# A change to a kernel

A Trainium2 kernel in raw Bass. Each change is traced through the code before it is run; then its result is given, and at the end why.

## The inputs

From the reference program:

~~~python
D_MODEL = 1024
BATCH = 1
SEQ = 512
DEPTH = 1
D_A = D_MODEL
K_A = 3
D_B = D_MODEL
K_B = 31
N_MEM = 256
N_HEADS = 4
HEAD_DIM = D_MODEL // N_HEADS
D_ATT = N_HEADS * HEAD_DIM
N_BRANCH = 3
D_FF = 2816
K_F = 3
EPS = 1e-6
IN_SPLITS = (3 * D_A, 3 * D_A + 2 * D_B, 3 * D_A + 2 * D_B + D_ATT)
D_IN = 3 * D_A + 2 * D_B + D_ATT + N_BRANCH * D_MODEL
N_MIXERS = 4
NEG = -1e30
BIG = 1e30
T5_BUCKETS = 32
T5_MAX_DIST = 128
ATTN_HEADS = 16
HEAD_DIM_2 = D_MODEL // ATTN_HEADS
KV_HEADS = 4
GQA = ATTN_HEADS // KV_HEADS
Q_BLOCK = 128
SWA_WINDOW = 128
RWKV_HEAD = 64
RWKV_HEADS = D_MODEL // RWKV_HEAD
RWKV_LORA_W = 64
RWKV_LORA_A = 64
RWKV_GN_EPS = 64e-5
NSA_CMP_LEN = 32
NSA_CMP_STRIDE = 16
NSA_CMP_HIDDEN = 128
NSA_SEL_LEN = 64
NSA_TOPK = 16
NSA_WINDOW = 512
NSA_SEL_QCHUNK = 64
LRU_WIDTH = 1280
LRU_BLOCKS = 16
LRU_BLOCK = LRU_WIDTH // LRU_BLOCKS
LRU_C = 8.0
CONV_WIDTH = 4
_drawn_inputs = setup_inputs
def setup_inputs(seed=0):
    out = dict(first_inputs(seed))
    for name, value in second_inputs(seed + 1).items():
        if name != "x":
            out[name + "_2"] = value
    return out
def setup_inputs(seed=0):
    import zlib
    import numpy as np
    out = dict(_drawn_inputs(seed))
    spreads = {}
    factors = {'norm_mix_g': 2.859,
     'norm_mem_g': 8.0,
     'b_gate': 8.0,
     'conv_b_bias': 4.177,
     'ln_b_g': 7.733,
     'ln_b_b': 8.0,
     'norm_ffn_g': 4.333,
     'norm_final_g': 2.913,
     'norm_g_2': 5.023,
     'a_sinks_2': 33.825}
    for name, (base, spread) in spreads.items():
        noise = np.random.default_rng([zlib.crc32(name.encode()), seed]).standard_normal(out[name].shape)
        drawn = base * np.exp(spread * noise) if base else spread * noise
        out[name] = __import__('jax').numpy.asarray(drawn.astype(out[name].dtype))
    for name, factor in factors.items():
        out[name] = (out[name] * factor).astype(out[name].dtype)
    return out
~~~

## The kernel

This version passes the check below. Parts that the changes do not touch are left out, as marked.

~~~python
from contextlib import ExitStack
import concourse.bass as bass
from concourse import mybir
F32 = mybir.dt.float32
F32R = mybir.dt.float32r
ALU = mybir.AluOpType
ACT = mybir.ActivationFunctionType
AX_X = mybir.AxisListType.X
P = 128
SEQ = 512
D = 1024
KT = D // P
MEM = 256
TAPS = 31
F_TILES = 22
HEADS_A, HEADS_B, KV_B = 4, 16, 4
WINDOW = 128
EPS = 1e-6
NEG = -1e30
UNIT = KT * P
SLOTS = 4
R_KV = 0
R_LONG = 4
R_Q = 8
R_SHORT = 10
R_MIX_A = 16
R_MIX_C = 20
R_MIX_B = 24
R_OUT = 28
R_UP = 30
R_DOWN = 41
R_QKV = 47
R_Z = 50
R_LAST = 52
ROUNDS = 54
DOWN_SKIPS = 4
X_TILES = (7, 8, 9, 10, 11, 12, 13, 14)
X_SQUARES = {1: (0, 1), 2: (2, 3), 3: (4, 5), 4: (6, 7)}
X_ROOT = 6
CONV_LONG = (5, 4)
CONV_Q = 4
CONV_SHORT = (6, 0, 2, 6, 0, 3)
CONV_A = (6, 5)
CONV_ENDS = 3
LN_MEAN = 4
LN_CENTRE = {5: (0, 1), 6: (2, 3), 7: (4, 5), 8: (6, 7)}
LN_TOTAL = 9
LN_ROOT = 10
LN_TILES = {11: (0, 1), 12: (2, 3), 13: (4, 5), 14: (6, 7)}
Z_BANK = 3
PARAMS = {}
# ... lines 52 to 57 left out
N_PARAMS = _at
N_MEM, N_X, N_LN, N_FFN, N_FINAL, N_LAST = range(6)
def build(nc, weights, x, mem, params, consts, table, onehot, out):
    with ExitStack() as ctx:
        base = 16512
        top = [0]
        def sb(name, shape, dt, kb=None):
            n = 4
            for v in shape[1:]:
                n *= v
            if kb is None:
                at = TEMPS + top[0]
                top[0] += (n + 31) // 32 * 32
            else:
                at = int(kb * 1024)
            return nc.alloc_sbuf_tensor_at(name, shape, dt, offset=base + at)
        TEMPS = 185 * 1024
        def sem(name):
            return ctx.enter_context(nc.semaphore(name))
        raw = [sb(f"w_raw{s}", [P, UNIT], F32, 4 * s) for s in range(SLOTS)]
        w_high = sb("w_high", [P, SLOTS, UNIT], F32R, 16)
        w_low = sb("w_low", [P, SLOTS, UNIT], F32R, 32)
# ... lines 80 to 82 left out
        x_in = sb("x_in", [P, KT, SEQ], F32, 97)
# ... lines 84 to 86 left out
        mem_high = sb("mem_high", [P, KT, MEM], F32R, 113)
        mem_low = sb("mem_low", [P, KT, MEM], F32R, 121)
# ... lines 89 to 93 left out
        mem_in = sb("mem_in", [P, KT, MEM], F32, 161)
        k_mem = sb("k_mem", [P, KT, MEM], F32, 161)
# ... lines 96 to 137 left out
        square = sb("square", [P, 2, SEQ], F32)
        sum_sq = sb("sum_sq", [P, SEQ], F32)
# ... lines 140 to 157 left out
        rstd_mem = gate[:, 0, 0:MEM]
        rstd2 = square[:, 0, :]
        probs_low = sb("probs_low", [P, 2, SEQ], F32R, square_at + 2)
        ones, ident = ones_sb[:, :], ident_sb[:, :]
        def col(name, j):
            return par[:, bass.ds(j + PARAMS[name], 1)]
        acc = ctx.enter_context(nc.psum_tensor("acc", [P, SLOTS, SEQ], F32))
        side = ctx.enter_context(nc.psum_tensor("side", [P, 4, SEQ], F32))
        strip_dram = nc.dram_tensor("strip_dram", [HEADS_B, 3 * P], F32, kind="Internal")
        rows_dram = nc.dram_tensor("rows_dram", [P, HEADS_B * 3 * P], F32, kind="Internal")
        landed = [sem(f"weights_landed{s}") for s in range(SLOTS)]
        weight_high = sem("weight_high")
        weight_low = sem("weight_low")
        unit_done = sem("unit_done")
        taken = [sem(f"result_taken{s}") for s in range(SLOTS)]
        x_landed = [sem(f"x_landed{i}") for i in range(2)]
        x_again = sem("x_again")
        mem_landed = [sem(f"mem_landed{i}") for i in range(2)]
        par_landed = sem("par_landed")
        consts_landed = sem("consts_landed")
        pads_set = sem("pads_set")
        squared = sem("squared")
        square_added = sem("square_added")
        sum_cleared = sem("sum_cleared")
# ... lines 182 to 185 left out
        rstd_ready = sem("rstd_ready")
        scaled = sem("scaled")
        act_high = sem("act_high")
        act_low = sem("act_low")
# ... lines 190 to 240 left out
        rstd_mem_kept = sem("rstd_mem_kept")
# ... lines 242 to 265 left out
        def uses(m, s):
            if not isinstance(m, int) or m < R_QKV:
                return m
            if m < R_LAST:
                return m - DOWN_SKIPS
            return R_Z - DOWN_SKIPS + m - R_LAST + (KT if s == Z_BANK else 0)
        def stats(norm, n):
            return (slice(4, 4 + n), 2) if norm == N_MEM else (slice(0, n), 3)
        def at_least(eng, s, n):
            if not isinstance(n, int) or n > 0:
                eng.wait_ge(s, n)
        def older(step):
            return sum(1 for t in range(step) if t % 8 >= 2)
        SILU_TILES = {2 * KT - 4: (0, 1, 2, 3, 4, 5), 2 * KT - 1: (6,)}
        GATE_TILES = {2 * KT - 2: (0, 1), 2 * KT - 1: (2, 3)}
        def take_window(act, it):
            p, n = it // 4, it % 4
            act.wait_ge(sw_pv, it + 1)
            act.activation(o2[:, 4 * p:4 * p + 4, n * P:(n + 1) * P],
                           acc[:, 2, :].rearrange("p (r c) -> p r c", r=4), ACT.Copy).then_inc(sw_out, 1)
        block = ctx.enter_context(nc.Block())
        @block.sync
        def _(sp):
            for s in range(2):
                sp.dma_start(raw[s][:, :], weights[s]).then_inc(landed[s], 16)
            for i in range(2):
                sp.dma_start(mem_in[:, 4 * i:4 * i + 4, :], mem[:, 4 * i:4 * i + 4, :]).then_inc(mem_landed[i], 16)
            for s in range(2, SLOTS):
                sp.dma_start(raw[s][:, :], weights[s]).then_inc(landed[s], 16)
            for i in range(2):
                sp.dma_start(x_in[:, 4 * i:4 * i + 4, :], x[:, 4 * i:4 * i + 4, :]).then_inc(x_landed[i], 16)
            with sp.Fori(1, ROUNDS) as m:
                for s in range(SLOTS):
                    sp.wait_ge(weight_low, 4 * m + (s - 3))
                    sp.dma_start(raw[s][:, :], weights[4 * m + s]).then_inc(landed[s], 16)
            for j in range(KT):
                sp.wait_ge(result_ready, j + 1)
                sp.dma_start(out[:, j, :], result[:, j, :]).then_inc(stored, 16)
            sp.wait_ge(stored, 16 * KT)
        @block.gpsimd
        def _(pool):
            pool.memset(long_u[:, :, 0:1], 0.0).then_inc(pads_set, 1)
            pool.memset(conv_sum, 0.0).then_inc(pads_set, 1)
            pool.memset(x_sum, 0.0).then_inc(pads_set, 1)
            pool.wait_ge(pads_set, 3)
            for k in range(KT):
                pool.wait_ge(squared, KT * N_X + k + 1)
                pool.wait_ge(square_added, KT * N_X + k)
                pool.tensor_tensor(x_sum, x_sum, square[:, k % 2, :], ALU.add)\
                    .then_inc(square_added, 1)
            pool.wait_ge(ln_low, KT)
            pool.dma_start(x1[:, :, :], x).then_inc(x_again, 16)
            pool.wait_ge(ffn_low, F_TILES)
            pool.dma_start(table_sb, table).then_inc(tables_landed, 16)
            pool.dma_start(onehot_sb, onehot[0:32, :]).then_inc(tables_landed, 16)
            pool.dma_start(neg_sb, onehot[32:48, :]).then_inc(tables_landed, 16)
            pool.wait_ge(strip_ready, 1)
            pool.dma_start(strip_dram[:, :], strip).then_inc(strip_stored, 16)
            pool.wait_ge(strip_stored, 16)
            row = HEADS_B * 3 * P
            pool.dma_start(rows_dram[:, :], bass.AP(strip_dram, 0, [[0, P], [1, row]])).then_inc(strip_stored, 16)
            pool.wait_ge(strip_stored, 32)
            toeplitz = bass.AP(rows_dram, P - 1, [[row - 1, P], [3 * P, HEADS_B], [1, 2 * P]])
            pool.wait_ge(unit_done, 4 * R_QKV)
            pool.dma_start(bias[:, :, :], toeplitz).then_inc(bias_landed, 16)
            pool.wait_ge(bias_landed, 16)
        @block.scalar
        def _(act):
            def round_high(m, s):
                if isinstance(m, int) and m >= ROUNDS:
                    return
                act.wait_ge(landed[s], 16 * m + 16)
                at_least(act, unit_done, 4 * m + (s - 3))
                act.activation(w_high[:, s, :], raw[s][:, :], ACT.Copy).then_inc(weight_high, 1)
            def ahead(m, s):
                round_high(m + (s + 2) // 4, (s + 2) % 4)
            def squares(norm, k, src, width, *waits):
                n = KT * norm + k
                for w in waits:
                    act.wait_ge(*w)
                at_least(act, square_added, n - 1)
                act.activation(square[:, k % 2, 0:width], src, ACT.Square).then_inc(squared, 1)
            def root(norm, n=SEQ // P):
                cols, _ = stats(norm, n)
                act.wait_ge(recip_done, norm + 1)
                act.activation(root_col[:, cols], stat_col[:, cols], ACT.Sqrt).then_inc(root_done, 1)
            def high_tiles(first, high, width):
                for k in range(KT):
                    act.wait_ge(scaled, first - KT + k + 1)
                    act.activation(high[:, k, :], part[:, k % 2, 0:width], ACT.Copy).then_inc(act_high, 1)
            def gate_of(m, half, bias_col=None):
                act.wait_ge(unit_done, 4 * m + (2 * half + 1))
                at_least(act, taken[2 * half + 1], m)
                act.activation(gate[:, half, :], acc[:, 2 * half, :], ACT.Sigmoid,
                               bias=0.0 if bias_col is None else bias_col).then_inc(taken[2 * half], 1)
            def x_high(k):
                act.wait_ge(scaled, k + 1)
                act.activation(h_high[:, k, :], part[:, k % 2, :], ACT.Copy).then_inc(act_high, 1)
            act.dma_start(par[:, :], params).then_inc(par_landed, 16)
            act.dma_start(ones, consts[:, 0:P]).then_inc(consts_landed, 16)
            act.dma_start(ident, consts[:, P:2 * P]).then_inc(consts_landed, 16)
            round_high(0, 0)
            round_high(0, 1)
            act.wait_ge(par_landed, 16)
            for k in range(KT):
                act.wait_ge(mem_landed[k // 4], 16)
                act.activation(mem_high[:, k, :], mem_in[:, k, :], ACT.Copy, scale=col("g_mem", k))\
                   .then_inc(act_high, 1)
            for m in range(R_KV, R_LONG):
                for s in range(SLOTS):
                    ahead(m, s)
                    if m == 0 and s == 0:
                        for k in range(KT):
                            squares(N_MEM, k, mem_in[:, k, :], MEM, (mem_landed[k // 4], 16))
                    if m == 0 and s == 2:
                        root(N_MEM, MEM // P)
                    for k in X_SQUARES.get(4 * m + s, ()):
                        squares(N_X, k, x_in[:, k, :], SEQ, (x_landed[k // 4], 16))
                    if m >= 2 and s % 2 == 1:
                        act.wait_ge(unit_done, 4 * m + s + 1)
                        at = 4 * P * (m - 2) + 2 * P * (s // 2)
                        for t in range(2):
                            act.activation(v_mem[:, t, at:at + 2 * P], acc[:, s - 1 + t, 0:2 * P], ACT.Copy,
                                           scale=root_col[:, 4 + t:5 + t]).then_inc(taken[s - 1 + t], 1)
                    if 4 * m + s == X_ROOT:
                        root(N_X)
                    if 4 * m + s - 1 in X_TILES:
                        x_high(X_TILES.index(4 * m + s - 1))
            for s in range(SLOTS):
                act.wait_ge(taken[s], 2)
            with act.Fori(R_LONG, R_Q) as m:
                for s in range(SLOTS):
                    ahead(m, s)
                    if s % 2 == 1:
                        gate_of(m, s // 2)
                        j = 2 * m + (s // 2 - 2 * R_LONG)
                        act.activation(k_high[:, j, :], k_mem[:, j, :], ACT.Copy).then_inc(key_high, 1)
            act.wait_ge(key_low, KT)
            for b in range(2):
                act.activation(v_high[:, b, :], v_mem[:, b, :], ACT.Copy).then_inc(value_high, 1)
            with act.Fori(R_Q, R_SHORT) as m:
                for s in range(SLOTS):
                    ahead(m, s)
                    act.wait_ge(unit_done, 4 * m + (s + 1))
                    act.activation(q_high[:, 4 * m + (s - 4 * R_Q), :], acc[:, s, :], ACT.Copy,
                                   scale=1.0 / 16).then_inc(query_high, 1)
            def attend(head, stage):
                if stage == 1:
# ... lines 414 to 419 left out
                if stage == 4:
                    act.wait_ge(probs_turned, head + 1)
                    at_least(act, pv_done, head)
                    for b in range(2):
                        act.activation(probs_high[:, b, :], side[:, 2 + b, :], ACT.Copy).then_inc(turned_high, 1)
                if stage == 0 and head:
                    head -= 1
# ... lines 427 to 448 left out
            def mix_round(m, first, branch, extra=None):
                for s in range(SLOTS):
                    ahead(m, s)
                    if s % 2 == 1:
                        gate_of(m, s // 2, col("gate_b", 2 * m + (s // 2 - 2 * first + KT * branch)))
                    if extra:
                        extra(m, s)
            def merge_high(m, s):
                if s % 2 == 1:
                    j = 2 * m + (s // 2 - 2 * R_MIX_B)
                    act.wait_ge(merge_done, j + (KT + 1))
                    act.activation(m_high[:, j, :], merged[:, j, :], ACT.Copy).then_inc(merged_high, 1)
# ... lines 461 to 479 left out
            def residual_round(m, first, norm, src, gained=False):
                for s in range(SLOTS):
                    ahead(m, s)
                    n = 4 * m + (s - 4 * first)
                    act.wait_ge(taken[s], uses(first, s) + 1 + (m - first))
                    at_least(act, square_added, n + (KT * norm - 1))
                    act.activation(square[:, s % 2, :], src[:, n, :], ACT.Square).then_inc(squared, 1)
                    if gained:
                        act.activation(xg_high[:, n, :], src[:, n, :], ACT.Copy, scale=col("g_ffn", n))\
                           .then_inc(gained_high, 1)
# ... lines 490 to 550 left out
            def exps(step):
                lo = 0 if step % 8 >= 2 else P
                pr, sm = sw_probs[step % 3], sw_small[step % 3]
                act.wait_ge(sw_minus, step + 1)
                act.wait_ge(sw_step, 6 * step + 6)
                for r in range(4):
                    act.activation(pr[:, r, lo:], pr[:, r, lo:], ACT.Exp, bias=sm[:, 0, r:r + 1],
                                   accum_out=sm[:, 1, r:r + 1]).then_inc(sw_exp, 1)
                act.activation(sm[:, 2, :], sm[:, 2, :], ACT.Exp).then_inc(sw_exp, 1)
            def gate_high(k):
                act.wait_ge(gated, k + 1)
                act.activation(o2_high[:, k, :], part[:, k % 2, :], ACT.Copy).then_inc(gated_high, 1)
            def silus(tiles):
                for k in tiles:
                    act.wait_ge(taken[Z_BANK], uses(R_Z, 0) + k + 1)
                    act.activation(z[:, k, :], z[:, k, :], ACT.Silu).then_inc(z_silu, 1)
# ... lines 567 to 603 left out
        def _(pe):
            def product(m, s, moving, width=SEQ, blocks=range(KT), bank=None, first=True, last=True,
                        used=None, ready=None, skip=0, ends=True):
                bank = s if bank is None else bank
                pe.wait_ge(weight_low, 4 * m + (s + 1))
                if first:
                    at_least(pe, taken[bank], uses(m, bank) if used is None else used)
                for b, k in enumerate(blocks):
                    if ready:
                        pe.wait_ge(ready[0], ready[1] + k + 1)
                    for w, v in ((w_high, 0), (w_high, 1), (w_low, 0)):
                        mm = pe.matmul(acc[:, bank, 0:width], w[:, s, (skip + b) * P:(skip + b + 1) * P],
                                       moving[v][:, k, :], start=first and b == 0 and w is w_high and v == 0,
                                       stop=last and b == len(blocks) - 1 and w is w_low)
                if ends:
                    mm.then_inc(unit_done, 1)
            def two(m, s, moving, ready, width=SEQ, between={}):
                for i in range(2):
                    pe.wait_ge(weight_low, 4 * m + (s + i + 1))
                    at_least(pe, taken[s + i], uses(m, s + i))
                for k in range(KT):
                    if k in between:
                        between[k]()
                    pe.wait_ge(ready[0], ready[1] + k + 1)
                    for i in range(2):
                        for w, v in ((w_high, 0), (w_high, 1), (w_low, 0)):
                            mm = pe.matmul(acc[:, s + i, 0:width], w[:, s + i, k * P:(k + 1) * P],
                                           moving[v][:, k, :], start=k == 0 and w is w_high and v == 0,
                                           stop=k == KT - 1 and w is w_low)
                        if k == KT - 1:
                            mm.then_inc(unit_done, 1)
            def rows(m, s, still, tiles, of=None):
                pe.wait_ge(weight_low, 4 * m + (s + 2))
                for i in range(2):
                    at_least(pe, taken[s + i], uses(m, s + i))
                half = tiles // 2
                for t in range(tiles) if of is None else of:
                    at = 2 * P * (t % half)
                    for k in range(KT):
                        for v, w in ((0, w_high), (0, w_low), (1, w_high)):
                            mm = pe.matmul(acc[:, s + t // half, at:at + 2 * P], still[v][:, k, t * P:(t + 1) * P],
                                           w[:, s:s + 2, k * P:(k + 1) * P], start=k == 0 and v == 0 and w is w_high,
                                           stop=k == KT - 1 and v == 1)
                if t == tiles - 1:
                    mm.then_inc(unit_done, 2)
            def total(norm, width):
                pe.wait_ge(square_added, KT * (norm + 1))
                bank = stats(norm, 1)[1]
                sums = x_sum if norm == N_X else sum_sq
                for t in range(width // P):
                    mm = pe.matmul(side[:, bank, t:t + 1], sums[:, t * P:(t + 1) * P], ones[:, 0:1],
                                   start=True, stop=True)
                mm.then_inc(stat_done, 1)
            def spread(norm, width):
                pe.wait_ge(root_done, norm + 1)
                cols, bank = stats(norm, width // P)
                for t in range(width // P):
                    mm = pe.matmul(side[:, bank, t * P:(t + 1) * P], root_col[:, cols][:, t:t + 1].broadcast_to((P, P)), ident,
                                   start=True, stop=True)
                mm.then_inc(rstd_ready, 1)
            h = (h_high, h_low)
            memory = (mem_high, mem_low)
            two(0, 0, memory, (act_low, 0), MEM)
            pe.wait_ge(consts_landed, 32)
            for i in range(2, 2 * SLOTS):
                product(i // 4, i % 4, memory, MEM)
                if i == 2:
                    total(N_MEM, MEM)
                if i == 3:
                    spread(N_MEM, MEM)
                if i == X_ROOT - 1:
                    total(N_X, SEQ)
                if i == X_ROOT:
                    spread(N_X, SEQ)
            for m in range(R_KV + 2, R_LONG):
                for s in (0, 2):
                    rows(m, s, memory, 2)
            two(R_LONG, 0, h, (act_low, KT))
            for s in range(2, SLOTS):
                product(R_LONG, s, h)
            with pe.Fori(R_LONG + 1, R_SHORT) as m:
                for s in range(SLOTS):
                    product(m, s, h)
            def attend(head, stage):
                if stage == 0:
# ... lines 689 to 692 left out
                    for t in range(4):
                        for d in range(2):
                            for query, key in ((q_high, k_high), (q_high, k_low), (q_low, k_high)):
                                mm = pe.matmul(side[:, t // 2, MEM * (t % 2):MEM * (t % 2) + MEM],
                                               query[:, 2 * head + d, t * P:(t + 1) * P], key[:, 2 * head + d, :],
                                               start=d == 0 and query is q_high and key is k_high,
                                               stop=d == 1 and query is q_low)
                    mm.then_inc(scores_done, 1)
                if stage == 3:
                    pe.wait_ge(probs_ready, 4 * head + 4)
                    at_least(pe, turned_low, 2 * head)
                    for t in range(4):
                        for b in range(2):
                            mm = pe.transpose(side[:, 2 + b, t * P:(t + 1) * P], probs[:, t, b * P:(b + 1) * P],
                                              ident)
                    mm.then_inc(probs_turned, 1)
                if stage == 5:
                    pe.wait_ge(value_low, 2)
                    pe.wait_ge(turned_low, 2 * head + 2)
                    for d in range(2):
                        for b in range(2):
                            for i, (v, p) in enumerate(((v_high, probs_high[:, b, :]), (v_high, probs_low[:, b, :]),
                                                        (v_low, probs_high[:, b, :]))):
                                mm = pe.matmul(side[:, d, :], v[:, b, (2 * head + d) * P:(2 * head + d + 1) * P],
                                               p, start=b == 0 and i == 0, stop=b == 1 and i == 2)
                    mm.then_inc(pv_done, 1)
            for i in range(2):
                for e in range(12):
# ... lines 721 to 728 left out
            def mix_round(m, moving):
                for s in range(SLOTS):
                    product(m, s, h if s % 2 == 0 else moving)
# ... lines 732 to 762 left out
            def down_body(i):
                for e in range(12):
                    m, s = 3 * i + (R_DOWN + e // 4), e % 4
                    blocks = (range(0, 8), range(8, 15), range(15, 22))[e % 3]
                    if e < 3:
                        pe.wait_ge(ffn_low, blocks[-1] + 1)
                    product(m, s, (f_high, f_low), blocks=blocks, bank=e // 3, first=e % 3 == 0,
                            last=e % 3 == 2, used=i + R_DOWN)
# ... lines 771 to 796 left out
            def window_of(step):
                g, n = 2 * (step // 8) + step % 2, step % 8 // 2
                return g, g // 2, 64 * (g % 2), n, (0, 1) if n else (1,)
            def scores(step):
                g, p, at, n, blocks = window_of(step)
                at_least(pe, sw_step, 6 * (step - 2) + 4)
                for r in range(4):
                    mm = pe.matmul(side[:, 2 * (step % 2) + r // 2, MEM * (r % 2) + P * blocks[0]:MEM * (r % 2) + MEM],
                                   q2[at:at + 64, 4 * p + r, n * P:(n + 1) * P],
                                   k2[at:at + 64, p, (n - 1 + blocks[0]) * P:(n + 1) * P], start=True, stop=True)
                mm.then_inc(sw_scores, 1)
            def turn(step):
                blocks = window_of(step)[4]
                pe.wait_ge(sw_ready, step + 1)
                at_least(pe, sw_own_turned, step)
                at_least(pe, sw_older_turned, older(step))
                for b in blocks:
                    for r in range(4):
                        mm = pe.transpose(acc[:, b, r * P:(r + 1) * P], sw_probs[step % 3][:, r, b * P:(b + 1) * P],
                                          ident)
                mm.then_inc(sw_turned, 1)
            def outputs(it):
                step = 2 * it
                n, blocks = window_of(step)[3:]
                pe.wait_ge(sw_own_turned, step + 2)
                at_least(pe, sw_older_turned, older(step + 2))
                at_least(pe, sw_out, it)
                for b in blocks:
                    for e in range(2):
                        g, _, at = window_of(step + e)[:3]
                        mm = pe.matmul(acc[at:at + 64, 2, :], v2[:, n - 1 + b, g * 64:(g + 1) * 64],
                                       sw_probs_t[(step + e) % 3][:, b, :], start=b == blocks[0], stop=b == 1)
                mm.then_inc(sw_pv, 1)
# ... lines 830 to 857 left out
        def _(dve):
            def take_low(m, s):
                if isinstance(m, int) and m >= ROUNDS:
                    return
                dve.wait_ge(weight_high, 4 * m + (s + 1))
                dve.tensor_tensor(w_low[:, s, :], raw[s][:, :], w_high[:, s, :].bitcast(F32), ALU.subtract)\
                   .then_inc(weight_low, 1)
            def ahead(m, s):
                take_low(m + (s + 2) // 4, (s + 2) % 4)
            def clear_sum(n):
                dve.memset(sum_sq[:, :], 0.0).then_inc(sum_cleared, 1)
            def add_square(norm, k, slot, width=SEQ):
                n = k + KT * norm
                dve.wait_ge(squared, n + 1)
                at_least(dve, square_added, n)
                dve.wait_ge(sum_cleared, norm + 1)
                dve.tensor_tensor(sum_sq[:, 0:width], sum_sq[:, 0:width], square[:, slot, 0:width], ALU.add)\
                   .then_inc(square_added, 1)
            def mean_square(norm, width):
                n = width // P
                cols, bank = stats(norm, n)
                dve.wait_ge(stat_done, norm + 1)
                dve.tensor_scalar(stat_col[:, cols], side[:, bank, 0:n], 1.0 / D, EPS, ALU.mult, ALU.add)\
                   .then_inc(stat_read, 1)
                dve.wait_ge(stat_read, norm + 1)
                dve.reciprocal(stat_col[:, cols], stat_col[:, cols]).then_inc(recip_done, 1)
                if norm != N_X:
                    clear_sum(norm + 1)
            def scale_tile(first, k, src, gain, width):
                dve.scalar_tensor_tensor(part[:, k % 2, 0:width], src, col(gain, k), side[:, 3, 0:width],
                                         ALU.mult, ALU.mult).then_inc(scaled, 1)
            def low_tile(first, k, high, low, width):
                dve.wait_ge(act_high, first + k + 1)
                dve.tensor_tensor(low[:, k, :], part[:, k % 2, 0:width], high[:, k, :].bitcast(F32), ALU.subtract)\
                   .then_inc(act_low, 1)
            def scale_all(norm, first, src, gain, high, low, width):
                dve.wait_ge(rstd_ready, norm + 1)
                for k in range(KT):
                    at_least(dve, act_low, first + k - 1)
                    scale_tile(first, k, src[:, k, :], gain, width)
                    if k:
                        low_tile(first, k - 1, high, low, width)
                low_tile(first, KT - 1, high, low, width)
            taps = list(range(1, TAPS)) + [0]
            def conv(tile, ops):
                for n in ops:
# ... lines 904 to 910 left out
                    if n == 0:
                        dve.wait_ge(taken[1 + 2 * (tile % 2)], R_LONG + tile // 2 + 1)
                        at_least(dve, conv_step, 32 * tile)
                        dve.tensor_scalar(conv_acc, long_u[:, tile, 0:SEQ], w, col("long_b", tile),
                                          ALU.mult, ALU.add).then_inc(conv_step, 1)
                    elif shift:
                        dve.wait_ge(conv_step, 32 * tile + n)
                        dve.scalar_tensor_tensor(conv_acc[:, shift:SEQ], long_u[:, tile, 1:SEQ + 1 - shift], w,
                                                 conv_acc[:, shift:SEQ], ALU.mult, ALU.add).then_inc(conv_step, 1)
                    else:
                        dve.wait_ge(conv_step, 32 * tile + n)
                        dve.scalar_tensor_tensor(long_u[:, tile, 1:SEQ + 1], long_u[:, tile, 1:SEQ + 1], w,
                                                 conv_acc, ALU.mult, ALU.add).then_inc(conv_step, 1)
            dve.memset(sum_sq[:, :], 0.0).then_inc(sum_cleared, 1)
            take_low(0, 0)
            take_low(0, 1)
            dve.wait_ge(par_landed, 16)
            for k in range(KT):
                dve.wait_ge(act_high, k + 1)
                dve.scalar_tensor_tensor(mem_low[:, k, :], mem_in[:, k, :], col("g_mem", k),
                                         mem_high[:, k, :].bitcast(F32), ALU.mult, ALU.subtract).then_inc(act_low, 1)
            for m in range(R_KV, R_LONG):
                for s in range(SLOTS):
                    ahead(m, s)
                    i = 4 * m + s
                    if i == 0:
                        for k in range(KT):
                            add_square(N_MEM, k, k % 2, MEM)
                    if i == 1:
                        mean_square(N_MEM, MEM)
                    for k in ((0, 1, 2) if i == 2 else (i,) if 2 < i < 2 * SLOTS else ()):
                        if k == 0:
                            dve.wait_ge(rstd_ready, N_MEM + 1)
                            dve.tensor_copy(rstd_mem, side[:, 2, 0:MEM]).then_inc(rstd_mem_kept, 1)
                            dve.wait_ge(rstd_mem_kept, 1)
                        dve.wait_ge(unit_done, k + 1)
                        dve.tensor_tensor(k_mem[:, k, :], acc[:, k % 4, 0:MEM], rstd_mem, ALU.mult)\
                           .then_inc(taken[k % 4], 1)
                    if i == X_ROOT:
                        mean_square(N_X, SEQ)
                    if i in X_TILES:
                        k = X_TILES.index(i)
                        if k == 0:
                            dve.wait_ge(rstd_ready, N_X + 1)
                        if k > 1:
                            dve.wait_ge(act_low, KT + k - 1)
                        scale_tile(KT, k, x_in[:, k, :], "g_mix", SEQ)
                        if k:
# ... lines 959 to 961 left out
            steps = TAPS + 1
            def conv_by(n, at=[0]):
                for _ in range(n):
                    conv(at[0] // steps, [at[0] % steps])
                    at[0] += 1
            for m in range(R_LONG, R_Q):
                for s in range(SLOTS):
# ... lines 969 to 971 left out
                    if s % 2 == 1:
                        half = s // 2
                        dve.wait_ge(taken[s - 1], m + 1)
                        dve.wait_ge(unit_done, 4 * m + (s + 1))
                        dve.tensor_tensor(long_u[:, 2 * (m - R_LONG) + half, 1:SEQ + 1], acc[:, s, :],
                                          gate[:, half, :], ALU.mult).then_inc(taken[s], 1)
                        j = 2 * (m - R_LONG) + half
                        dve.wait_ge(key_high, j + 1)
                        dve.tensor_tensor(k_low[:, j, :], k_mem[:, j, :], k_high[:, j, :].bitcast(F32),
                                          ALU.subtract).then_inc(key_low, 1)
            for m in range(R_Q, R_SHORT):
                for s in range(SLOTS):
# ... lines 984 to 987 left out
                    dve.scalar_tensor_tensor(q_low[:, j, :], acc[:, s, :], 1.0 / 16, q_high[:, j, :].bitcast(F32),
                                             ALU.mult, ALU.subtract).then_inc(taken[s], 1)
                    if j in (1, 2):
                        dve.wait_ge(value_high, 2)
                        dve.tensor_tensor(v_low[:, j - 1, :], v_mem[:, j - 1, :], v_high[:, j - 1, :].bitcast(F32),
                                          ALU.subtract).then_inc(value_low, 1)
            def attend(head, stage):
                if stage == 1:
# ... lines 996 to 1077 left out
            def conv_part(m, s):
                conv_by(CONV_A[s % 2])
# ... lines 1080 to 1110 left out
            def merge_low(m, s):
                if s % 2 == 1:
                    j = 2 * m + (s // 2 - 2 * R_MIX_B)
                    dve.wait_ge(merged_high, j + 1)
                    dve.tensor_tensor(m_low[:, j, :], merged[:, j, :], m_high[:, j, :].bitcast(F32), ALU.subtract)\
                       .then_inc(merged_low, 1)
# ... lines 1117 to 1119 left out
            def residual_round(m, first, norm, dst, src, gained=False):
                for s in range(SLOTS):
                    ahead(m, s)
                    n = 4 * m + (s - 4 * first)
                    dve.wait_ge(unit_done, 4 * m + (s + 1))
                    dve.tensor_tensor(dst[:, n, :], acc[:, s, :], src[:, n, :], ALU.add).then_inc(taken[s], 1)
                    add_square(norm, n, s % 2)
                    if gained:
                        dve.wait_ge(gained_high, n + 1)
                        dve.scalar_tensor_tensor(xg_low[:, n, :], dst[:, n, :], col("g_ffn", n),
                                                 xg_high[:, n, :].bitcast(F32), ALU.mult, ALU.subtract)\
                           .then_inc(gained_low, 1)
# ... lines 1132 to 1208 left out
            def root_times(k):
                dve.wait_ge(unit_done, 4 * R_QKV + k + 1)
                dst, scale = (q2[:, k, :], 1.0 / 8) if k < KT else (k2[:, k - KT, :], 1.0)
                dve.scalar_tensor_tensor(dst, acc[:, k % 4, :], scale, rstd2, ALU.mult, ALU.mult)\
                   .then_inc(taken[k % 4], 1)
# ... lines 1214 to 1260 left out
            def normalised(step):
                lo = 0 if step % 8 >= 2 else P
                pr, sm = sw_probs[step % 3], sw_small[step % 3]
                dve.wait_ge(sw_exp, 5 * step + 5)
                dve.tensor_tensor(sm[:, 4, :], sm[:, 1, :], sm[:, 2, :], ALU.add).then_inc(sw_sum, 1)
                dve.wait_ge(sw_sum, step + 1)
                dve.reciprocal(sm[:, 4, :], sm[:, 4, :]).then_inc(sw_recip, 1)
                dve.wait_ge(sw_recip, step + 1)
                dve.tensor_tensor(pr[:, :, lo:], pr[:, :, lo:],
                                  sm[:, 4, :].unsqueeze(2).broadcast_to((P, 4, 2 * P - lo)), ALU.mult)\
                   .then_inc(sw_ready, 1)
            def gate_tile(k):
                dve.wait_ge(z_silu, k + 1)
                dve.wait_ge(sw_out, 4 * (k // 4) + 4)
                at_least(dve, gated_low, k - 1)
                dve.tensor_tensor(part[:, k % 2, :], o2[:, k, :], z[:, k, :], ALU.mult).then_inc(gated, 1)
            def gated_low_of(k):
                dve.wait_ge(gated_high, k + 1)
                dve.tensor_tensor(o2_low[:, k, :], part[:, k % 2, :], o2_high[:, k, :].bitcast(F32), ALU.subtract)\
                   .then_inc(gated_low, 1)
            def gate_result(j):
                dve.wait_ge(unit_done, 4 * R_Z + j + 1)
                dve.tensor_tensor(z[:, j, :], acc[:, Z_BANK, :], rstd2, ALU.mult).then_inc(taken[Z_BANK], 1)
# ... lines 1284 to 1334 left out
def kernel(**inputs):
# ... lines 1336 to 1339 left out
    def units(w):
        n = w.shape[1] // P
        return w.reshape(KT, P, n, P).transpose(2, 1, 0, 3).reshape(n, P, UNIT)
    def pairs(u, v):
        return np.stack([u, v], 1).reshape(-1, P, UNIT)
# ... lines 1345 to 1358 left out
    weights = np.concatenate([
        units(a["w_kv"][0]), pairs(ug, u), wq,
        np.stack([gc, v, gb], 1).reshape(-1, P, UNIT),
        pairs(g0, units(a["w_a_out"][0])), pairs(g2, units(a["w_att_out"][0])), pairs(g1, units(a["w_b_out"][0])),
        units(a["w_o"][0]), pairs(w_up[:F_TILES], w_up[F_TILES:]), down_units.reshape(-1, P, UNIT),
        units(qkv), units(w_z), units(w_last),
    ])
    def channels(t):
        return np.ascontiguousarray(t.reshape(-1, KT, P).transpose(2, 1, 0))
    def cols(t):
        t = np.atleast_2d(t)
        return t.reshape(t.shape[0], -1, P).transpose(2, 1, 0).reshape(P, -1)
# ... lines 1371 to 1386 left out
    args = [nc.dram_tensor(n, v.shape, mybir.dt.from_np(v.dtype), kind="ExternalInput").ap()
            for n, v in arrays.items()]
    out = nc.dram_tensor("out", (P, KT, SEQ), F32, kind="ExternalOutput").ap()
# ... lines 1390 to 1394 left out
~~~

## The check

Each version is built for the chip and then run in the instruction-level simulator with its race detector on. The run must end, and the outputs must be finite and agree with the reference within bounds. A version can fail by a data race, a semaphore race, a deadlock, NaN or inf, wrong values, a read of memory that it has not written, or a refusal by the build. The simulator fills memory that was never written with NaN and refuses most reads of bytes that still belong to an earlier tile.

## Change 1, to the kernel above

~~~diff
--- before.py
+++ after.py
@@ -34,9 +34,14 @@
 R_LAST = 52
 ROUNDS = 54
 DOWN_SKIPS = 4
-X_TILES = (7, 8, 9, 10, 11, 12, 13, 14)
-X_SQUARES = {1: (0, 1), 2: (2, 3), 3: (4, 5), 4: (6, 7)}
-X_ROOT = 6
+X_TILES = {12: (0, 1), 13: (2, 3), 14: (4, 5), 15: (6, 7)}
+X_SQUARES = {4: (0, 1), 5: (2, 3), 9: (6, 7)}
+X_SQUARES_EARLY = {8: (4, 5)}
+X_ROOT = 10
+K_TILES = {4: (0, 1, 2, 3), 5: (4,), 6: (5,), 7: (6,)}
+K_TILES_EARLY = {8: (7,)}
+CHUNKS = 4
+CHUNK = UNIT // CHUNKS
 CONV_LONG = (5, 4)
 CONV_Q = 4
 CONV_SHORT = (6, 0, 2, 6, 0, 3)
@@ -166,13 +171,16 @@
         strip_dram = nc.dram_tensor("strip_dram", [HEADS_B, 3 * P], F32, kind="Internal")
         rows_dram = nc.dram_tensor("rows_dram", [P, HEADS_B * 3 * P], F32, kind="Internal")
         landed = [sem(f"weights_landed{s}") for s in range(SLOTS)]
+        first_landed = sem("first_landed")
+        chunk_high = sem("chunk_high")
+        chunk_low = sem("chunk_low")
         weight_high = sem("weight_high")
         weight_low = sem("weight_low")
         unit_done = sem("unit_done")
         taken = [sem(f"result_taken{s}") for s in range(SLOTS)]
         x_landed = [sem(f"x_landed{i}") for i in range(2)]
         x_again = sem("x_again")
-        mem_landed = [sem(f"mem_landed{i}") for i in range(2)]
+        mem_landed = [sem(f"mem_landed{i}") for i in range(CHUNKS)]
         par_landed = sem("par_landed")
         consts_landed = sem("consts_landed")
         pads_set = sem("pads_set")
@@ -286,18 +294,31 @@
         block = ctx.enter_context(nc.Block())
         @block.sync
         def _(sp):
-            for s in range(2):
-                sp.dma_start(raw[s][:, :], weights[s]).then_inc(landed[s], 16)
-            for i in range(2):
-                sp.dma_start(mem_in[:, 4 * i:4 * i + 4, :], mem[:, 4 * i:4 * i + 4, :]).then_inc(mem_landed[i], 16)
+            for c in range(CHUNKS):
+                at = c * CHUNK
+                sp.dma_start(mem_in[:, 2 * c:2 * c + 2, :], mem[:, 2 * c:2 * c + 2, :]).then_inc(mem_landed[c], 16)
+                for s in range(2):
+                    sp.dma_start(raw[s][:, at:at + CHUNK], weights[s, :, at:at + CHUNK]).then_inc(first_landed, 16)
             for s in range(2, SLOTS):
                 sp.dma_start(raw[s][:, :], weights[s]).then_inc(landed[s], 16)
-            for i in range(2):
+            def load(m, s):
+                sp.wait_ge(weight_low, 4 * m + (s - 3))
+                sp.dma_start(raw[s][:, :], weights[4 * m + s]).then_inc(landed[s], 16)
+            def load_x(i):
                 sp.dma_start(x_in[:, 4 * i:4 * i + 4, :], x[:, 4 * i:4 * i + 4, :]).then_inc(x_landed[i], 16)
-            with sp.Fori(1, ROUNDS) as m:
-                for s in range(SLOTS):
-                    sp.wait_ge(weight_low, 4 * m + (s - 3))
-                    sp.dma_start(raw[s][:, :], weights[4 * m + s]).then_inc(landed[s], 16)
+            load(1, 0)
+            load(1, 1)
+            load_x(0)
+            load(1, 2)
+            load(1, 3)
+            load(2, 0)
+            load(2, 1)
+            load_x(1)
+            load(2, 2)
+            load(2, 3)
+            with sp.Fori(3, ROUNDS) as m:
+                for s in range(SLOTS):
+                    load(m, s)
             for j in range(KT):
                 sp.wait_ge(result_ready, j + 1)
                 sp.dma_start(out[:, j, :], result[:, j, :]).then_inc(stored, 16)
@@ -334,7 +355,7 @@
             def round_high(m, s):
                 if isinstance(m, int) and m >= ROUNDS:
                     return
-                act.wait_ge(landed[s], 16 * m + 16)
+                act.wait_ge(landed[s], 16 * m + (16 if s >= 2 else 0))
                 at_least(act, unit_done, 4 * m + (s - 3))
                 act.activation(w_high[:, s, :], raw[s][:, :], ACT.Copy).then_inc(weight_high, 1)
             def ahead(m, s):
@@ -364,33 +385,46 @@
             act.dma_start(par[:, :], params).then_inc(par_landed, 16)
             act.dma_start(ones, consts[:, 0:P]).then_inc(consts_landed, 16)
             act.dma_start(ident, consts[:, P:2 * P]).then_inc(consts_landed, 16)
-            round_high(0, 0)
-            round_high(0, 1)
-            act.wait_ge(par_landed, 16)
-            for k in range(KT):
-                act.wait_ge(mem_landed[k // 4], 16)
-                act.activation(mem_high[:, k, :], mem_in[:, k, :], ACT.Copy, scale=col("g_mem", k))\
-                   .then_inc(act_high, 1)
+            for c in range(CHUNKS):
+                act.wait_ge(first_landed, 32 * c + 32)
+                for s in range(2):
+                    at = c * CHUNK
+                    act.activation(w_high[:, s, at:at + CHUNK], raw[s][:, at:at + CHUNK], ACT.Copy)\
+                       .then_inc(chunk_high if c < CHUNKS - 1 else weight_high, 1)
+                if c == 0:
+                    act.wait_ge(par_landed, 16)
+                act.wait_ge(mem_landed[c], 16)
+                for k in range(2 * c, 2 * c + 2):
+                    act.activation(mem_high[:, k, :], mem_in[:, k, :], ACT.Copy, scale=col("g_mem", k))\
+                       .then_inc(act_high, 1)
+            def mem_squares(j):
+                if j == 3:
+                    act.wait_ge(square_added, 2)
+                act.activation((sum_sq if j == 0 else square[:, j % 2, :]).rearrange("p (a b) -> p a b", a=2),
+                               mem_in[:, 2 * j:2 * j + 2, :], ACT.Square).then_inc(squared, 2)
+            mem_squares(0)
+            mem_squares(1)
             for m in range(R_KV, R_LONG):
                 for s in range(SLOTS):
+                    for k in X_SQUARES_EARLY.get(4 * m + s, ()):
+                        squares(N_X, k, x_in[:, k, :], SEQ, (x_landed[k // 4], 16))
                     ahead(m, s)
-                    if m == 0 and s == 0:
-                        for k in range(KT):
-                            squares(N_MEM, k, mem_in[:, k, :], MEM, (mem_landed[k // 4], 16))
+                    if m == 0 and s < 2:
+                        mem_squares(2 + s)
                     if m == 0 and s == 2:
                         root(N_MEM, MEM // P)
                     for k in X_SQUARES.get(4 * m + s, ()):
                         squares(N_X, k, x_in[:, k, :], SEQ, (x_landed[k // 4], 16))
+                    if 4 * m + s == X_ROOT:
+                        root(N_X)
+                    for k in X_TILES.get(4 * m + s, ()):
+                        x_high(k)
                     if m >= 2 and s % 2 == 1:
                         act.wait_ge(unit_done, 4 * m + s + 1)
                         at = 4 * P * (m - 2) + 2 * P * (s // 2)
                         for t in range(2):
                             act.activation(v_mem[:, t, at:at + 2 * P], acc[:, s - 1 + t, 0:2 * P], ACT.Copy,
                                            scale=root_col[:, 4 + t:5 + t]).then_inc(taken[s - 1 + t], 1)
-                    if 4 * m + s == X_ROOT:
-                        root(N_X)
-                    if 4 * m + s - 1 in X_TILES:
-                        x_high(X_TILES.index(4 * m + s - 1))
             for s in range(SLOTS):
                 act.wait_ge(taken[s], 2)
             with act.Fori(R_LONG, R_Q) as m:
@@ -663,21 +697,41 @@
                 mm.then_inc(rstd_ready, 1)
             h = (h_high, h_low)
             memory = (mem_high, mem_low)
-            two(0, 0, memory, (act_low, 0), MEM)
+            for k in range(KT):
+                c = k // 2
+                if k % 2 == 0 and c < CHUNKS - 1:
+                    pe.wait_ge(chunk_low, 2 * c + 2)
+                if k == 2 * CHUNKS - 2:
+                    pe.wait_ge(weight_low, 2)
+                pe.wait_ge(act_low, k + 1)
+                for s in range(2):
+                    for w, v in ((w_high, 0), (w_high, 1), (w_low, 0)):
+                        mm = pe.matmul(acc[:, s, 0:MEM], w[:, s, k * P:(k + 1) * P], memory[v][:, k, :],
+                                       start=k == 0 and w is w_high and v == 0, stop=k == KT - 1 and w is w_low)
+                    if k == KT - 1:
+                        mm.then_inc(unit_done, 1)
             pe.wait_ge(consts_landed, 32)
-            for i in range(2, 2 * SLOTS):
-                product(i // 4, i % 4, memory, MEM)
-                if i == 2:
-                    total(N_MEM, MEM)
-                if i == 3:
+            for i in range(2, SLOTS):
+                product(0, i, memory, MEM)
+            total(N_MEM, MEM)
+            for s in range(2):
+                pe.wait_ge(weight_low, 4 + s + 1)
+                for k in range(KT):
+                    for w, v in ((w_high, 0), (w_high, 1), (w_low, 0)):
+                        mm = pe.matmul(side[:, s, 0:MEM], w[:, s, k * P:(k + 1) * P], memory[v][:, k, :],
+                                       start=k == 0 and w is w_high and v == 0, stop=k == KT - 1 and w is w_low)
+                mm.then_inc(unit_done, 1)
+                if s == 0:
                     spread(N_MEM, MEM)
-                if i == X_ROOT - 1:
-                    total(N_X, SEQ)
-                if i == X_ROOT:
-                    spread(N_X, SEQ)
-            for m in range(R_KV + 2, R_LONG):
-                for s in (0, 2):
-                    rows(m, s, memory, 2)
+            for s in range(2, SLOTS):
+                product(1, s, memory, MEM)
+            rows(R_KV + 2, 0, memory, 2)
+            rows(R_KV + 2, 2, memory, 2, range(1))
+            total(N_X, SEQ)
+            rows(R_KV + 2, 2, memory, 2, range(1, 2))
+            spread(N_X, SEQ)
+            for s in (0, 2):
+                rows(R_KV + 3, s, memory, 2)
             two(R_LONG, 0, h, (act_low, KT))
             for s in range(2, SLOTS):
                 product(R_LONG, s, h)
@@ -870,7 +924,7 @@
                 n = k + KT * norm
                 dve.wait_ge(squared, n + 1)
                 at_least(dve, square_added, n)
-                dve.wait_ge(sum_cleared, norm + 1)
+                dve.wait_ge(sum_cleared, norm)
                 dve.tensor_tensor(sum_sq[:, 0:width], sum_sq[:, 0:width], square[:, slot, 0:width], ALU.add)\
                    .then_inc(square_added, 1)
             def mean_square(norm, width):
@@ -921,35 +975,54 @@
                         dve.wait_ge(conv_step, 32 * tile + n)
                         dve.scalar_tensor_tensor(long_u[:, tile, 1:SEQ + 1], long_u[:, tile, 1:SEQ + 1], w,
                                                  conv_acc, ALU.mult, ALU.add).then_inc(conv_step, 1)
-            dve.memset(sum_sq[:, :], 0.0).then_inc(sum_cleared, 1)
-            take_low(0, 0)
-            take_low(0, 1)
-            dve.wait_ge(par_landed, 16)
-            for k in range(KT):
-                dve.wait_ge(act_high, k + 1)
-                dve.scalar_tensor_tensor(mem_low[:, k, :], mem_in[:, k, :], col("g_mem", k),
-                                         mem_high[:, k, :].bitcast(F32), ALU.mult, ALU.subtract).then_inc(act_low, 1)
+            for c in range(CHUNKS):
+                for s in range(2):
+                    at = c * CHUNK
+                    if c < CHUNKS - 1:
+                        dve.wait_ge(chunk_high, 2 * c + s + 1)
+                    else:
+                        dve.wait_ge(weight_high, s + 1)
+                    dve.tensor_tensor(w_low[:, s, at:at + CHUNK], raw[s][:, at:at + CHUNK],
+                                      w_high[:, s, at:at + CHUNK].bitcast(F32), ALU.subtract)\
+                       .then_inc(chunk_low if c < CHUNKS - 1 else weight_low, 1)
+                dve.wait_ge(par_landed, 16)
+                for k in range(2 * c, 2 * c + 2):
+                    dve.wait_ge(act_high, k + 1)
+                    dve.scalar_tensor_tensor(mem_low[:, k, :], mem_in[:, k, :], col("g_mem", k),
+                                             mem_high[:, k, :].bitcast(F32), ALU.mult, ALU.subtract)\
+                       .then_inc(act_low, 1)
+            def add_mem_squares(j):
+                dve.wait_ge(squared, 2 * j + 2)
+                at_least(dve, square_added, 2 * j - 2)
+                dve.tensor_tensor(sum_sq[:, :], sum_sq[:, :], square[:, j % 2, :], ALU.add).then_inc(square_added, 2)
+            def take_k(k):
+                if k == 0:
+                    dve.wait_ge(rstd_ready, N_MEM + 1)
+                    dve.tensor_copy(rstd_mem, side[:, 2, 0:MEM]).then_inc(rstd_mem_kept, 1)
+                    dve.wait_ge(rstd_mem_kept, 1)
+                dve.wait_ge(unit_done, k + 1)
+                bank = side[:, k - 4, 0:MEM] if k in (4, 5) else acc[:, k % 4, 0:MEM]
+                dve.tensor_tensor(k_mem[:, k, :], bank, rstd_mem, ALU.mult).then_inc(taken[k % 4], 1)
+            add_mem_squares(1)
             for m in range(R_KV, R_LONG):
                 for s in range(SLOTS):
+                    i = 4 * m + s
+                    for k in K_TILES_EARLY.get(i, ()):
+                        take_k(k)
                     ahead(m, s)
-                    i = 4 * m + s
-                    if i == 0:
-                        for k in range(KT):
-                            add_square(N_MEM, k, k % 2, MEM)
+                    if i < 2:
+                        add_mem_squares(2 + i)
                     if i == 1:
+                        dve.wait_ge(square_added, 6)
+                        dve.tensor_tensor(sum_sq[:, 0:MEM], sum_sq[:, 0:MEM], sum_sq[:, MEM:2 * MEM], ALU.add)\
+                           .then_inc(square_added, 2)
+                    if i == 2:
                         mean_square(N_MEM, MEM)
-                    for k in ((0, 1, 2) if i == 2 else (i,) if 2 < i < 2 * SLOTS else ()):
-                        if k == 0:
-                            dve.wait_ge(rstd_ready, N_MEM + 1)
-                            dve.tensor_copy(rstd_mem, side[:, 2, 0:MEM]).then_inc(rstd_mem_kept, 1)
-                            dve.wait_ge(rstd_mem_kept, 1)
-                        dve.wait_ge(unit_done, k + 1)
-                        dve.tensor_tensor(k_mem[:, k, :], acc[:, k % 4, 0:MEM], rstd_mem, ALU.mult)\
-                           .then_inc(taken[k % 4], 1)
+                    for k in K_TILES.get(i, ()):
+                        take_k(k)
                     if i == X_ROOT:
                         mean_square(N_X, SEQ)
-                    if i in X_TILES:
-                        k = X_TILES.index(i)
+                    for k in X_TILES.get(i, ()):
                         if k == 0:
                             dve.wait_ge(rstd_ready, N_X + 1)
                         if k > 1:
~~~

### Trace

1. Hunks in order.
- Constants: `X_TILES` becomes a dict (i = 12 to 15), `X_SQUARES` moves to 4, 5, 8, 9, `X_ROOT` is 10, K tables are new, and `CHUNK` is 1024/4 = 256.
- Semaphores: `first_landed`, `chunk_high` and `chunk_low` are new; `mem_landed` grows to 4.
- sp: memory and slots 0 and 1 of `raw` are loaded in four chunks; rounds 1 and 2 are unrolled with `load_x` between them.
- `round_high`: the wait is 16m for s < 2.
- act: chunked `w_high` and `mem_high`; `mem_squares` writes `sum_sq` and `square`; the order inside rounds changes.
- pe: chunked first pair; units 4 and 5 go to `side` banks 0 and 1; the third round is split around `total(N_X)`.
- dve: `sum_cleared` wait drops by one; chunked `w_low`, `add_mem_squares`, `take_k`, and new tile tables.

2. sp start. For c = 0..3 it issues mem chunk c, then `raw[0]` and `raw[1]` chunks, each with `.then_inc(first_landed, 16)`. No wait stands between the eight weight DMAs, so all can be in flight together on one semaphore. The final total is 128.

3. act start. At c = 0 it runs `act.wait_ge(first_landed, 32 * c + 32)`, so 32, then reads `raw[0][:, 0:256]` and `raw[1][:, 0:256]`. Can 32 arrive without both chunk-0 DMAs having landed? Each DMA adds up to 16 unit increments from independent SDMA engines. The Trainium skill page "DMA: Bandwidth & Descriptors" states that completion is not FIFO per issuing engine, and that two in-flight DMAs sharing one semaphore can fill each other's count. Example: 15 increments from `raw[0]` chunk 0, 16 from `raw[1]` chunk 0 and 1 from `raw[0]` chunk 1 make 32, with one engine's part of chunk 0 missing. The same holds at 64 and 96. Only 128, at c = 3, names the whole set.

4. Does another line close this? `mem_landed[c]` comes after the `w_high` activations and counts another DMA. `par_landed` likewise. sp does not wait on `first_landed`. Nothing closes it. The wait is met by different sets of increments, and the read of `raw` behind it is unprotected.

5. Handover to round 1. `load(1, 0)` waits `weight_low` at 4 - 3 = 1, which only the last slot-0 chunk raises; earlier chunks precede it on dve, whose queue is strict FIFO. It brings `landed[0]` to 16, and `round_high(1, 0)` waits 16*1 + 0 = 16. Slot 2 reaches 32 and waits 32. Last trip m = 53: slot 0 has had 53 increments, 848 = 16*53. These counts agree, with one DMA of a slot in flight.

6. Chunks on act, dve, pe. `chunk_high` reaches 6, dve waits 2c + s + 1 = 1..6, and then `weight_high` 1 and 2. pe waits `chunk_low` 2, 4, 6 at k = 0, 2, 4 and `weight_low` 2 at k = 6. A chunk holds two k blocks of 128. No count is missing.

7. Memory squares. j = 0 writes all 512 columns of `sum_sq`, replacing the memset. j = 1 writes `square[:, 1]`, j = 2 `square[:, 0]`, and j = 3 `square[:, 1]` after `square_added` 2. dve adds at `squared` 4, 6, 8 with `square_added` becoming 2, 4, 6; folding the halves gives 8. `total(N_MEM)` waits 8, as `KT * 1`. The x squares wait at least 7, which means 8, and the pool adds start at 8.

8. `sum_cleared`. The opening memset's increment is gone and the printed wait drops from `norm + 1` to `norm`, the same shift. Any wait in `ln_work` is left out and is not guessed at.

9. `side` banks. Units 4 and 5 write banks 0 and 1 while bank 2 holds `total` and `spread`; the banks differ. `take_k(4)` and `take_k(5)` wait `unit_done` 5 and 6 and raise `taken[0]` and `taken[1]` to 2, which `rows(2, 0)` waits for. The later bank users come behind that on pe. `k_mem` shares 161 KiB with `mem_in`, but `take_k(0)` follows `rstd_ready` 1, hence all squares, and also the dve reads of `mem_in`, since pe waits `act_low` 8 before `spread`.

10. Deadlock around the root of memory. At i = 2 act runs `round_high(1, 0)` before `root`; dve runs `take_low(1, 0)` then `mean_square`, needing `stat_done` 1. pe reaches `total` after units 2 and 3, whose `weight_low` 4 came at i = 1. `spread` follows unit 4, with `weight_low` 5 already made. It moves on.

11. Deadlock in the middle. `take_k(7)` at i = 8 needs `unit_done` 8, which needs `weight_low` 8 from i = 5. `squares(4)` at i = 8 needs `x_landed[1]`, issued once `weight_low` passes 6. `rows(2, 2, range(1))` needs `weight_low` 12, made at i = 9, and skips its increment because t is 0; the second call adds 2, giving 12. act at i = 10 needs only 9 for `round_high(3, 0)`, so `root(N_X)` is reached; `mean_square(N_X)` has `total` before it.

12. Last trips. At i = 12 act needs `unit_done` 11, then `scaled` 1 and 2, while dve runs scale 0, scale 1, low 0. At i = 13 scale 2 waits `act_low` 9, from low 0. At i = 15 act needs `unit_done` 14, then 16 after the x tiles; both come from `rows(3, ...)`. Part of the dve low-tile lines is left out, and the printed order forms no cycle.

13. Weighing. The later reordering closes on counts. The shared `first_landed` stays open at thresholds 32, 64 and 96, and the first is met at act's first weight read. The stale read of `raw` it would permit is its consequence, so a data-race report is the second candidate. The forecast is a semaphore race on `first_landed`.

Verdict before the run: it fails with a semaphore race (chance of passing: 10 in 100).

### Result

The version failed with a semaphore race.

~~~text
SemaphoreRace: Activation (I-264) waits for semaphore $104 first_landed >= 32, which can be met by SP (I-121) (incremented it to 16), SP (I-122) (incremented it to 32) and also by SP (I-127) (incremented it to 80), SP (I-128) (incremented it to 96): on hardware the wait may pass after either.
~~~

## Trying a fix

Steps 2 and 3 found it: I-121 and I-122 are chunk 0's weight DMAs, I-127 and I-128 chunk 2's, all on $104, against I-264's threshold 32. Each chunk needs its own full total; `mem_landed[c]` can count its three DMAs to 48, without another semaphore.

~~~diff
--- before.py
+++ after.py
@@ -172,5 +172,4 @@
         rows_dram = nc.dram_tensor("rows_dram", [P, HEADS_B * 3 * P], F32, kind="Internal")
         landed = [sem(f"weights_landed{s}") for s in range(SLOTS)]
-        first_landed = sem("first_landed")
         chunk_high = sem("chunk_high")
         chunk_low = sem("chunk_low")
@@ -299,5 +298,5 @@
                 sp.dma_start(mem_in[:, 2 * c:2 * c + 2, :], mem[:, 2 * c:2 * c + 2, :]).then_inc(mem_landed[c], 16)
                 for s in range(2):
-                    sp.dma_start(raw[s][:, at:at + CHUNK], weights[s, :, at:at + CHUNK]).then_inc(first_landed, 16)
+                    sp.dma_start(raw[s][:, at:at + CHUNK], weights[s, :, at:at + CHUNK]).then_inc(mem_landed[c], 16)
             for s in range(2, SLOTS):
                 sp.dma_start(raw[s][:, :], weights[s]).then_inc(landed[s], 16)
@@ -387,5 +386,5 @@
             act.dma_start(ident, consts[:, P:2 * P]).then_inc(consts_landed, 16)
             for c in range(CHUNKS):
-                act.wait_ge(first_landed, 32 * c + 32)
+                act.wait_ge(mem_landed[c], 48)
                 for s in range(2):
                     at = c * CHUNK
@@ -394,5 +393,4 @@
                 if c == 0:
                     act.wait_ge(par_landed, 16)
-                act.wait_ge(mem_landed[c], 16)
                 for k in range(2 * c, 2 * c + 2):
                     act.activation(mem_high[:, k, :], mem_in[:, k, :], ACT.Copy, scale=col("g_mem", k))\
~~~

Exactly three DMAs raise each `mem_landed[c]`, so 48 requires all their increments and no other chunk can supply any. The old wait for 16 goes, since the wait for 48 before it already covers it. Both the `w_high` and `mem_high` reads follow the wait for 48. The chunked loads remain, and one semaphore fewer is needed. The remaining risk is a later fault in the reordered rounds or in left-out users of `sum_cleared`; the printed counts close. Chance of passing: 82 in 100.

The patched version passed the check.

The pass confirms that the shared count was the only fault the check found here; the patched version was not run on a chip. The patch cures it and adds some order: rounding a weight chunk into `w_high` now also waits for that chunk's part of `mem_in`, which the rounding does not read. That overlap is given up; the chunked loads stay. The forecast's risk in left-out users of `sum_cleared` did not show.

## Why change 1 failed

The deciding rule is in the Trainium skill page "DMA: Bandwidth & Descriptors": loads in flight together on one semaphore can fill each other's count, so a threshold below their total names no particular load. A chip can be harmed: the page reports, from one trn2 test program, partitions of a freshly landed chunk read stale. Before the change, `landed[s]` was per slot and each next load waited on `weight_low`.

The trace in hindsight. The forecast before the run was right. Steps 2 to 4 decided it, and the message names the wait and the value that they named; its second pair of loads is a different one from the load in step 3's example. That example is itself off in one detail. By the same page, an engine's increment lands only after that engine's earlier writes, and both chunk 0 loads cover 128 partitions and so use all 16 engines. The engine that still owes the increment of `raw[0]` chunk 0 can therefore not have given that of `raw[1]` chunk 0. Fifteen increments from each of the two chunk 0 loads and two from other engines' parts of `raw[0]` chunk 1 also make 32, so the step's conclusion holds. Step 8 left `ln_work` open and step 12 rested partly on omitted low-tile lines. The patched version keeps all of that code, so the pass shows that the check finds no fault there, and likewise for the orders in steps 7 and 9 to 11. No second fault was named.

To carry over. When loads share a semaphore, such as the chunks of one larger load, check for each wait on it that every increment which the wait does not count is ordered after the wait, or after the increments that it counts. Otherwise wait for the full sum, or give each chunk its own semaphore.
